# Input-projection phase: adaLN modulation sums moved from TensorE to VectorE, with the token schedule, load order and low-part split assignment reworked

A Trainium2 kernel in Tile, reviewed for correctness before it was run.

## The reference

~~~python
import jax, jax.numpy as jnp
from jax import lax
import numpy as np
D_MODEL = 1024
BATCH = 1
SEQ = 256
DEPTH = 1
MLA_HEADS = 8
MLA_NOPE_DIM = 64
MLA_ROPE_DIM = 32
MLA_V_DIM = 64
MLA_Q_RANK = 256
MLA_KV_RANK = 128
MLA_WIDTH = MLA_HEADS * MLA_V_DIM
MOBA_HEADS = 8
MOBA_HEAD_DIM = 64
MOBA_WIDTH = MOBA_HEADS * MOBA_HEAD_DIM
MOBA_BLOCK = 256
MOBA_TOPK = 3
MOBA_Q_CHUNK = 16
ATTN_Q_BLOCK = 128
ROPE_THETA = 10000.0
EPS = 1e-6
N_BRANCHES = 2
IN_SIZES = (MLA_Q_RANK, MLA_KV_RANK, MLA_ROPE_DIM, MLA_WIDTH,
            MOBA_WIDTH, MOBA_WIDTH, MOBA_WIDTH, MOBA_WIDTH, N_BRANCHES * D_MODEL)
D_IN = MLA_Q_RANK + MLA_KV_RANK + MLA_ROPE_DIM + MLA_WIDTH + 4 * MOBA_WIDTH + N_BRANCHES * D_MODEL
kernel_name = "hybrid_mla_moba_gated_parallel"
def rms_norm(t, g):
    tf = t.astype(jnp.float32)
    tf = tf * lax.rsqrt(jnp.mean(tf * tf, axis=-1, keepdims=True) + EPS)
    return (tf * g.astype(jnp.float32)).astype(t.dtype)
def apply_rope(t, positions):
    half = t.shape[-1] // 2
    inv_freq = ROPE_THETA ** (-jnp.arange(half, dtype=jnp.float32) / half)
    ang = positions.astype(jnp.float32)[:, :, None, None] * inv_freq
    cos, sin = jnp.cos(ang), jnp.sin(ang)
    tf = t.astype(jnp.float32)
    t1, t2 = tf[..., :half], tf[..., half:]
    return jnp.concatenate([t1 * cos - t2 * sin, t2 * cos + t1 * sin], axis=-1).astype(t.dtype)
def split_cols(t, sizes):
    outs, start = [], 0
    for n in sizes:
        outs.append(t[..., start:start + n])
        start += n
    return outs
def causal_dense_attention(q, k, v, scale):
    B, S, H, _ = q.shape
    kpos = jnp.arange(S)
    def one_block(i):
        start = i * ATTN_Q_BLOCK
        qb = lax.dynamic_slice_in_dim(q, start, ATTN_Q_BLOCK, axis=1)
        s = jnp.einsum('bqhd,bkhd->bhqk', qb, k).astype(jnp.float32) * scale
        qpos = start + jnp.arange(ATTN_Q_BLOCK)
        s = jnp.where(kpos[None, :] <= qpos[:, None], s, -jnp.inf)
        p = jax.nn.softmax(s, axis=-1).astype(v.dtype)
        return jnp.einsum('bhqk,bkhd->bqhd', p, v)
    out = lax.map(one_block, jnp.arange(S // ATTN_Q_BLOCK))
    return out.transpose(1, 0, 2, 3, 4).reshape(B, S, H, v.shape[-1])
def moba_attention(q, k, v):
    B, S, H, dh = q.shape
    nb = -(-S // MOBA_BLOCK)
    n_top = min(MOBA_TOPK, nb)
    pad = nb * MOBA_BLOCK - S
    kp = jnp.pad(k, ((0, 0), (0, pad), (0, 0), (0, 0)))
    vp = jnp.pad(v, ((0, 0), (0, pad), (0, 0), (0, 0)))
    kb = kp.reshape(B, nb, MOBA_BLOCK, H, dh).transpose(0, 3, 1, 2, 4)
    vb = vp.reshape(B, nb, MOBA_BLOCK, H, dh).transpose(0, 3, 1, 2, 4)
    kmean = jnp.mean(kb.astype(jnp.float32), axis=3)
    scale = dh ** -0.5
    bi = jnp.arange(B)[:, None, None, None]
    hi = jnp.arange(H)[None, :, None, None]
    in_blk = jnp.arange(MOBA_BLOCK)
    blk_ids = jnp.arange(nb)
    n_sel = n_top * MOBA_BLOCK
    def one_chunk(i):
        start = i * MOBA_Q_CHUNK
        qc = lax.dynamic_slice_in_dim(q, start, MOBA_Q_CHUNK, axis=1)
        qpos = start + jnp.arange(MOBA_Q_CHUNK)
        own = start // MOBA_BLOCK
        gate = jnp.einsum('bqhd,bhnd->bhqn', qc.astype(jnp.float32), kmean)
        gate = jnp.where(blk_ids < own, gate, -jnp.inf)
        _, idx = lax.top_k(gate, n_top)
        valid = jnp.arange(n_top) < own
        k_sel = kb[bi, hi, idx]
        v_sel = vb[bi, hi, idx]
        s_sel = jnp.einsum('bqhd,bhqnkd->bhqnk', qc, k_sel).astype(jnp.float32) * scale
        s_sel = jnp.where(valid[:, None], s_sel, -jnp.inf)
        k_own = lax.dynamic_index_in_dim(kb, own, axis=2, keepdims=False)
        v_own = lax.dynamic_index_in_dim(vb, own, axis=2, keepdims=False)
        s_own = jnp.einsum('bqhd,bhkd->bhqk', qc, k_own).astype(jnp.float32) * scale
        kpos_own = own * MOBA_BLOCK + in_blk
        s_own = jnp.where(kpos_own[None, :] <= qpos[:, None], s_own, -jnp.inf)
        s = jnp.concatenate([s_sel.reshape(B, H, MOBA_Q_CHUNK, n_sel), s_own], axis=-1)
        p = jax.nn.softmax(s, axis=-1).astype(v.dtype)
        p_sel = p[..., :n_sel].reshape(B, H, MOBA_Q_CHUNK, n_top, MOBA_BLOCK)
        p_own = p[..., n_sel:]
        return (jnp.einsum('bhqnk,bhqnkd->bqhd', p_sel, v_sel)
                + jnp.einsum('bhqk,bhkd->bqhd', p_own, v_own))
    out = lax.map(one_chunk, jnp.arange(S // MOBA_Q_CHUNK))
    return out.transpose(1, 0, 2, 3, 4).reshape(B, S, H, dh)
def setup_inputs(seed: int = 0) -> dict:
    key = jax.random.key(seed)
    ks = jax.random.split(key, 20)
    def w(k, shape, fan_in, mult=1.0):
        return jax.random.normal(k, shape, jnp.float32) * (mult * fan_in ** -0.5)
    def gain(k, n):
        return 1.0 + 0.05 * jax.random.normal(k, (DEPTH, n), jnp.float32)
    x = jax.random.normal(ks[0], (BATCH, SEQ, D_MODEL), jnp.float32)
    c = jax.random.normal(ks[1], (BATCH, D_MODEL), jnp.float32)
    offset = jax.random.randint(ks[2], (BATCH, 1), 0, 1024, dtype=jnp.int32)
    positions = (offset + jnp.arange(SEQ, dtype=jnp.int32)[None, :]).astype(jnp.int32)
    return {
        "x": x,
        "c": c,
        "positions": positions,
        "w_ada": w(ks[3], (DEPTH, D_MODEL, 3 * D_MODEL), D_MODEL, 0.5),
        "b_ada": 0.01 * jax.random.normal(ks[4], (DEPTH, 3 * D_MODEL), jnp.float32),
        "g_pre": gain(ks[5], D_MODEL),
        "g_post": gain(ks[6], D_MODEL),
        "w_in": w(ks[7], (DEPTH, D_MODEL, D_IN), D_MODEL),
        "g_q_lat": gain(ks[8], MLA_Q_RANK),
        "w_uq": w(ks[9], (DEPTH, MLA_Q_RANK, MLA_HEADS * (MLA_NOPE_DIM + MLA_ROPE_DIM)), MLA_Q_RANK),
        "g_kv_lat": gain(ks[10], MLA_KV_RANK),
        "w_ukv": w(ks[11], (DEPTH, MLA_KV_RANK, MLA_HEADS * (MLA_NOPE_DIM + MLA_V_DIM)), MLA_KV_RANK),
        "w_o_mla": w(ks[12], (DEPTH, MLA_WIDTH, D_MODEL), MLA_WIDTH),
        "w_o_moba": w(ks[13], (DEPTH, MOBA_WIDTH, D_MODEL), MOBA_WIDTH),
        "b_merge": 0.01 * jax.random.normal(ks[14], (DEPTH, N_BRANCHES * D_MODEL), jnp.float32),
        "w_out": w(ks[15], (DEPTH, D_MODEL, D_MODEL), D_MODEL),
    }
def reference(x, c, positions, w_ada, b_ada, g_pre, g_post, w_in, g_q_lat, w_uq,
              g_kv_lat, w_ukv, w_o_mla, w_o_moba, b_merge, w_out):
    B, S, D = x.shape
    for l in range(DEPTH):
        mod = jax.nn.silu(c) @ w_ada[l] + b_ada[l]
        shift, scale, gate = jnp.split(mod, 3, axis=-1)
        h = rms_norm(x, g_pre[l]) * (1 + scale[:, None, :]) + shift[:, None, :]
        proj = h @ w_in[l]
        (q_lat, kv_lat, k_rope, z_mla, q_mb, k_mb, v_mb, z_mb,
         merge_logits) = split_cols(proj, IN_SIZES)
        q = (rms_norm(q_lat, g_q_lat[l]) @ w_uq[l]).reshape(B, S, MLA_HEADS, MLA_NOPE_DIM + MLA_ROPE_DIM)
        q_nope, q_pe = q[..., :MLA_NOPE_DIM], q[..., MLA_NOPE_DIM:]
        kv = (rms_norm(kv_lat, g_kv_lat[l]) @ w_ukv[l]).reshape(B, S, MLA_HEADS, MLA_NOPE_DIM + MLA_V_DIM)
        k_nope, v_mla = kv[..., :MLA_NOPE_DIM], kv[..., MLA_NOPE_DIM:]
        q_pe = apply_rope(q_pe, positions)
        k_pe = apply_rope(k_rope[:, :, None, :], positions)
        q_full = jnp.concatenate([q_nope, q_pe], axis=-1)
        k_full = jnp.concatenate([k_nope, jnp.broadcast_to(k_pe, (B, S, MLA_HEADS, MLA_ROPE_DIM))], axis=-1)
        o_mla = causal_dense_attention(q_full, k_full, v_mla,
                                       (MLA_NOPE_DIM + MLA_ROPE_DIM) ** -0.5).reshape(B, S, MLA_WIDTH)
        y_mla = (o_mla * jax.nn.silu(z_mla)) @ w_o_mla[l]
        qm = apply_rope(q_mb.reshape(B, S, MOBA_HEADS, MOBA_HEAD_DIM), positions)
        km = apply_rope(k_mb.reshape(B, S, MOBA_HEADS, MOBA_HEAD_DIM), positions)
        vm = v_mb.reshape(B, S, MOBA_HEADS, MOBA_HEAD_DIM)
        o_mb = moba_attention(qm, km, vm).reshape(B, S, MOBA_WIDTH)
        y_mb = (o_mb * jax.nn.silu(z_mb)) @ w_o_moba[l]
        gates = jax.nn.sigmoid(merge_logits + b_merge[l])
        g_a, g_b = jnp.split(gates, 2, axis=-1)
        y = (g_a * y_mla + g_b * y_mb) @ w_out[l]
        x = x + gate[:, None, :] * rms_norm(y, g_post[l])
    return x
_drawn_inputs = setup_inputs
def setup_inputs(seed=0):
    import zlib
    import numpy as np
    out = dict(_drawn_inputs(seed))
    spreads = {}
    factors = {'b_ada': 4.086, 'g_post': 3.644, 'g_q_lat': 8.0, 'g_kv_lat': 4.383, 'b_merge': 8.0}
    for name, (base, spread) in spreads.items():
        noise = np.random.default_rng([zlib.crc32(name.encode()), seed]).standard_normal(out[name].shape)
        drawn = base * np.exp(spread * noise) if base else spread * noise
        out[name] = __import__('jax').numpy.asarray(drawn.astype(out[name].dtype))
    for name, factor in factors.items():
        out[name] = (out[name] * factor).astype(out[name].dtype)
    return out
~~~

## The kernel before

This version passed the check below.

~~~python
import math
from contextlib import ExitStack
import numpy as np
import concourse.bass as bass
import concourse.tile as tile
from concourse import mybir
from concourse._compat import with_exitstack
FT = mybir.dt.float32
FR = mybir.dt.float32r
I32 = mybir.dt.int32
AF = mybir.ActivationFunctionType
OP = mybir.AluOpType
AX = mybir.AxisListType
PSUM = bass.MemoryType.PSUM
P = 128
D = 1024
S = 256
H = 8
KT = D // P
EPS = 1e-6
N1 = 1536
NL = 416
MAGIC = 1.5 * 2.0 ** 23
ORDER = ([("g", 8 + i) for i in range(3)] + [("b", i) for i in range(4)] + [("g", i) for i in range(11, 16)]
         + [("a", 0), ("g", 0), ("a", 1), ("g", 1), ("a", 2), ("g", 2), ("a", 3)] + [("g", i) for i in range(3, 8)])
LOADS = "a00 a01 w00 w01 a10 a11 p " + " ".join(f"w{j}0 w{j}1 a{j + 1}0 a{j + 1}1" for j in range(1, 7)) + " w70 w71 m"
START = "A E T B H s F d h s d s d"
STEP = "s P0q P0k P0v P1q A d E s P1k P1v d P2q T B H F h s d P2k P2v"
LAST = "P0v P1v P2v V P0q P0k P1q P2q P1k P2k"
POOL_LOW = [(17, 1), (18, 1), (19, 1), (20, 1), (21, 1), (22, 1), (23, 1), (24, 1), (25, 1), (27, 1), (28, 1), (29, 1), (30, 0), (30, 1), (31, 1), (32, 1), (33, 1), (36, 1), (37, 1), (38, 1), (39, 0), (39, 1), (40, 1), (41, 0), (41, 1), (42, 1), (43, 1), (44, 1), (45, 1), (46, 1), (47, 1), (48, 1), (49, 1), (50, 1), (51, 1), (52, 1), (53, 1), (54, 1), (55, 1)]
def _cut(v, bits):
    m, e = np.frexp(v)
    return float(np.ldexp(np.floor(np.ldexp(m, bits)), int(e) - bits))
SIN = [float(np.float32((-1.0) ** i / math.factorial(2 * i + 1))) for i in range(10)]
_TP = 2.0 * np.pi
_C1 = _cut(_TP, 12)
_C2 = _cut(_TP - _C1, 12)
_C3 = float(np.float32(_TP - _C1 - _C2))
@with_exitstack
def hybrid_layer_kernel(ctx: ExitStack, tc: tile.TileContext, x, cols, pos, cst, gpost, bgate,
                        wada, wadag, win1, winl, win2, wuq, wukv, wo, wout, out):
    nc = tc.nc
    sb = ctx.enter_context(tc.tile_pool(name="sb", bufs=1))
    rg = ctx.enter_context(tc.tile_pool(name="rg", bufs=3))
    wk = ctx.enter_context(tc.tile_pool(name="wk", bufs=2))
    ps = ctx.enter_context(tc.tile_pool(name="ps", bufs=2, space=PSUM))
    mm = nc.tensor.matmul
    act = nc.scalar.activation
    V = nc.vector
    G = nc.gpsimd
    last_ins = {}
    def ordered(eng, f, *a, **k):
        if eng in last_ins:
            with tc.issue_after(last_ins[eng]):
                r = f(*a, **k)
        else:
            r = f(*a, **k)
        last_ins[eng] = r.ins
        return r
    def bank(tag):
        return ps.tile([P, 512], FT, name=tag)
    xs = sb.tile([P, 2, D], FT, name="xs", tag="xk")
    colt = sb.tile([P, 51], FT, name="colt")
    cstt = sb.tile([P, 416], FT, name="cstt")
    post = sb.tile([P, 2], I32, name="post")
    nc.sync.dma_start(xs[:, 0, :], x[0:P, :])
    nc.sync.dma_start(colt, cols)
    nc.sync.dma_start(xs[:, 1, :], x[P:S, :])
    dl = [nc.sync.dma_start(cstt[:, :160], cst[:, :160]).ins]
    invf = cstt[:, 0:32]
    ident = cstt[:, 32:160]
    mask = cstt[:, 160:416]
    c_col, bsh, bsc, gpre = colt[:, 0:8], colt[:, 8:16], colt[:, 16:24], colt[:, 24:32]
    gq, gkv, bm = colt[:, 32:34], colt[:, 34:35], colt[:, 35:51]
    raws, got, w1s, w2s = {}, {}, {}, {}
    RAW, RING = 5, 5
    def raw(key, src, c0, c1):
        if key not in raws:
            raws[key] = rg.tile([P, 2048], FT, name="raw", bufs=RAW)
            held[0] += 1
        with tc.issue_after(dl[-1]):
            dl.append(nc.sync.dma_start(raws[key][:, c0:c1], src[:, c0:c1]).ins)
        got[key] = c1
    ones = sb.tile([P, P], FT, name="ones")
    G.memset(ones, 1.0)
    onesr = sb.tile([P, P], FR, name="onesr")
    G.tensor_copy(onesr, ones)
    mhalf = sb.tile([P, 4], FT, name="mhalf")
    G.memset(mhalf, -0.5)
    bmh = sb.tile([P, 16], FT, name="bmh")
    sc = sb.tile([P, 8], FT, name="sc")
    scp = sb.tile([P, KT, 32], FT, name="scp", tag="vg")
    G.memset(scp, 0.0)
    act(sc, c_col, AF.Tanh, scale=0.5)
    V.scalar_tensor_tensor(sc, sc, 1.0, c_col, op0=OP.add, op1=OP.mult)
    V.tensor_scalar(sc, sc, 0.5, None, op0=OP.mult)
    V.tensor_copy(scp[:, :, 0], sc)
    V.tensor_scalar(bsc, bsc, 1.0, None, op0=OP.add)
    V.tensor_scalar(bmh, bm, 0.5, None, op0=OP.mult)
    posf = sb.tile([P, 2], FT, name="posf")
    ssin = sb.tile([P, 2, 2, 32], FT, name="ssin")
    cos = sb.tile([P, 2, 32], FT, name="cos")
    def rope_tables():
        work = wk.tile([P, 4, 2, 2, 32], FT, name="angles", tag="sq", bufs=1)
        ang, kk, tmp = (work[:, i] for i in range(3))
        r, k, u = ang[:, 1], kk[:, 1], tmp[:, 1]
        G.tensor_copy(posf, post)
        for t in range(2):
            G.tensor_scalar(r[:, t], invf, posf[:, t:t + 1], None, op0=OP.mult)
        for step in (2.0 ** 24, 2.0 ** 12, 1.0):
            G.tensor_scalar(k, r, float(1.0 / _TP), MAGIC * step, op0=OP.mult, op1=OP.add)
            G.tensor_scalar(k, k, MAGIC * step, None, op0=OP.subtract)
            for cc in (_C1, _C2, _C3):
                G.tensor_scalar(u, k, cc, None, op0=OP.mult)
                G.tensor_tensor(r, r, u, op=OP.subtract)
        G.tensor_scalar(u, r, 0.0, -2.0, op0=OP.max, op1=OP.mult)
        G.tensor_tensor(u, u, r, op=OP.add)
        G.tensor_scalar(ang[:, 0], u, float(np.float32(np.pi / 2)), None, op0=OP.add)
        G.tensor_tensor(kk, ang, ang, op=OP.mult)
        G.tensor_scalar(tmp, kk, SIN[-1], SIN[-2], op0=OP.mult, op1=OP.add)
        for cc in SIN[-3::-1]:
            G.tensor_tensor(tmp, tmp, kk, op=OP.mult)
            G.tensor_scalar(tmp, tmp, cc, None, op0=OP.add)
        G.tensor_tensor(ang, tmp, ang, op=OP.mult)
        G.tensor_copy(cos, ang[:, 0])
        G.tensor_copy(ssin[:, :, 1, :], ang[:, 1])
        G.tensor_scalar(ssin[:, :, 0, :], ang[:, 1], -1.0, None, op0=OP.mult)
    ROW, COL = 0, 256
    rws = {}
    def ada_rows(j):
        r = raws["ada", j].rearrange("p (k n) -> p k n", k=KT)
        assert got["ada", j] == 2048
        for k in range(KT):
            g = 32 * (k % 4)
            ordered("T", mm, bR[g:g + 32, ROW:ROW + 256], scp[:, k], r[:, k], start=(k < 4), stop=(k >= 4),
                    skip_group_check=True)
        release()
    def ada_evac(j):
        rws[j] = wk.tile([P, 256], FT, name="rws", tag="acc", bufs=2)
        ordered("A", act, rws[j], bR[:, ROW:ROW + 256], AF.Copy)
    def ada_cols(j):
        r = rws.pop(j)
        for i in range(2):
            ordered("T", mm, bR[:, COL + 8 * i + j:COL + 1 + 8 * i + j], r[:, i * P:(i + 1) * P], ones[:, 0:1],
                    start=False, stop=True, skip_group_check=True)
    def ada_ab(j):
        ab = hab[j] = wk.tile([P, 2], FT, name="ab", bufs=2)
        ordered("V", V.scalar_tensor_tensor, ab[:, 1:2], bR[:, COL + 8 + j:COL + 9 + j], bsc[:, j:j + 1],
                gpre[:, j:j + 1], op0=OP.add, op1=OP.mult)
        ordered("V", V.tensor_tensor, ab[:, 0:1], bR[:, COL + j:COL + 1 + j], bsh[:, j:j + 1], op=OP.add)
    stream = [(("w", j), win1[j], N1, 2) for j in range(KT)]
    stream += [(("l", i), winl[i], 4 * NL, 1) for i in range(2)]
    stream += [(("f", 0), win2[0], 2048, 1), (("f", 1), win2[1], 2048, 1), (("uq",), wuq, 1536, 1),
               (("ukv",), wukv, 1024, 1)]
    stream += [(("f", i), win2[i], 2048, 1) for i in range(2, 12)]
    stream += [(("o" + "ba"[i // 2], i % 2), wo[i], 2048, 1) for i in range(4)]
    stream += [(("out", i // 2, i % 2), wout[i], 2048, 1) for i in range(4)]
    def ada_part(j, h):
        return (("ada", j), wada[j], 1024 * h, 1024 * h + 1024)
    def w_part(j, h):
        cuts = ((0, 1024), (1024, N1))[h]
        return (("w", j), win1[j]) + cuts
    loads = []
    for t in LOADS.split():
        if t in 'pm':
            loads.append(t)
            continue
        loads.append((ada_part if t[0] == 'a' else w_part)(int(t[1]), int(t[2])))
    splits, order = [], []
    for key, src, n, parts in stream:
        if key[0] != "w":
            loads.append((key, src, 0, n))
        if key == ("out", 0, 0):
            order.append(("gate", 0))
            splits += [(("gate", 0), ("gate",), 0, a, a + 512) for a in (0, 512)]
        size = 2 * NL if key[0] == "l" else 1024
        for i, c0 in enumerate(range(0, n, size)):
            m = min(size, n - c0)
            order.append(key + (i,))
            cut = size // 2
            splits += [(key + (i,), key, c0, a, e) for a, e in ((0, min(cut, m)), (cut, m)) if a < m]
        if key[0] == "f" and key[1] >= 8:
            loads.append((("g", key[1] - 8), wadag[key[1] - 8], 0, 2048))
    held, finished = [0], set()
    def pump():
        while loads and (loads[0] in ('p', 'm') or held[0] < RAW or loads[0][0] in raws):
            if loads[0] in ('p', 'm'):
                with tc.issue_after(dl[-1]):
                    dl.append((nc.sync.dma_start(post, pos) if loads.pop(0) == 'p' else nc.sync.dma_start(mask, cst[:, 160:])).ins)
                continue
            raw(*loads.pop(0))
    def release():
        held[0] -= 1
        pump()
    def split_one():
        if not splits:
            return False
        u, key, c0, a, b = splits[0]
        if key not in raws or got.get(key, 2048) < c0 + b:
            return False
        if a == 0:
            i = order.index(u)
            if i >= RING and order[i - RING] not in finished:
                return False
            w1s[u] = rg.tile([P, 1024], FR, name="w1", bufs=RING)
            w2s[u] = rg.tile([P, 1024], FR, name="w2", bufs=RING)
        splits.pop(0)
        r = raws[key][:, c0 + a:c0 + b]
        w = key[0] == "w"
        free = lambda eng, f, *a, **k: f(*a, **k)
        o = ordered if w else free
        if u == ("w", 0, 0) and a == 0:
            o("V", V.tensor_copy, w1s[u][:, a:b], r)
        else:
            o("A", act, w1s[u][:, a:b], r, AF.Copy)
        rel = key != ("gate",) and (not splits or splits[0][1] != key)
        if w:
            subs.append((u, key, a, b, r, rel))
            return True
        eng = "G" if (order.index(u), a // 512) in POOL_LOW else "V"
        free(eng, dict(V=V, G=G)[eng].tensor_tensor, w2s[u][:, a:b], r, w1s[u][:, a:b], op=OP.subtract)
        if rel:
            release()
        return True
    subs = []
    def sub_one():
        u, key, a, b, r, rel = subs.pop(0)
        ordered("V", V.tensor_tensor, w2s[u][:, a:b], r, w1s[u][:, a:b], op=OP.subtract)
        if rel:
            release()
    def split_ahead():
        while split_one():
            pass
    def weights(u, k=None):
        while any(x[0] == u for x in splits):
            assert split_one(), u
        w = w1s[u], w2s[u]
        if k is None:
            return w
        return tuple(x.rearrange("p (k n) -> p k n", k=k) for x in w)
    def done_with(*us):
        finished.update(us)
        split_ahead()
    pump()
    xnT = sb.tile([P, KT, S], FT, name="xnT", tag="big0")
    ss = sb.tile([P, 2], FT, name="ss")
    rs = sb.tile([P, 2], FT, name="rs")
    scr = xnT.rearrange("p k n -> p (k n)")[:, 0:D]
    xn = {}
    bV = [bank("pv") for _ in range(2)]
    for _ in range(12):
        mm(bV[0][:, :P], ones, ones, start=True, stop=True)
    for t in range(2):
        act(scr, xs[:, t, :], AF.Square, accum_out=ss[:, t:t + 1])
    bR = bank("tr")
    for t in range(2):
        V.tensor_scalar(rs[:, t:t + 1], ss[:, t:t + 1], 1.0 / D, EPS, op0=OP.mult, op1=OP.add)
        pw = G.tensor_tensor(rs[:, t:t + 1], rs[:, t:t + 1], mhalf[:, 0:1], op=OP.pow)
        xn[t] = wk.tile([P, D], FT, name="xn", tag="xn", bufs=2)
        ordered("V", V.tensor_scalar, xn[t], xs[:, t, :], rs[:, t:t + 1], None, op0=OP.mult)
        for g in range(2):
            b = bank(("acc", "sc")[g])
            for i in range(4):
                c0 = (4 * g + i) * P
                nc.tensor.transpose(b[:, i * P:(i + 1) * P], xn[t][:, c0:c0 + P], ident)
            dst, src = xnT[:, 4 * g:4 * g + 4, t * P:(t + 1) * P], b.rearrange("p (k n) -> p k n", k=4)
            if g == 0:
                act(dst, src, AF.Copy)
            else:
                ordered("V", V.tensor_copy, dst, src)
    h1 = sb.tile([P, KT, S], FR, name="h1", tag="hy1")
    h2 = sb.tile([P, KT, S], FR, name="h2", tag="hy2")
    bQ = [bank("acc") for _ in range(2)]
    bK = [bank("sc") for _ in range(2)]
    accs = [(bQ[0], 0, 0, 512, 0), (bQ[1], 1, 0, 512, 0), (bK[0], 0, 512, 512, 0), (bK[1], 1, 512, 512, 0),
            (bV[0], 0, 0, 512, 1), (bV[1], 1, 0, 512, 1)]
    hfs, hab = {}, {}
    def h_act(j):
        hfs[j] = wk.tile([P, S], FT, name="hf", tag="hf", bufs=2)
        ab = hab[j]
        ordered("A", act, h1[:, j], xnT[:, j], AF.Identity, scale=ab[:, 1:2], bias=ab[:, 0:1])
    def h_full(j):
        ab = hab[j]
        ordered("A", act, hfs[j], xnT[:, j], AF.Identity, scale=ab[:, 1:2], bias=ab[:, 0:1])
    def h_low(j):
        ordered("V", V.tensor_tensor, h2[:, j], hfs.pop(j), h1[:, j], op=OP.subtract)
    def proj(j, which, lst, hard=True):
        for b, t, o, n, u in lst:
            w1, w2 = w1s["w", j, u], w2s["w", j, u]
            assert not any(x[0] == ("w", j, u) and x[3] < o + n and o < x[4] for x in splits)
            assert which < 2 or not any(x[0] == ("w", j, u) and x[2] < o + n and o < x[3] for x in subs)
            ha, wa = ((h1, w1), (h2, w1), (h1, w2))[which]
            m = (ordered if hard else lambda e, f, *a, **k: f(*a, **k))("T", mm, b[:, :n], ha[:, j, t * P:(t + 1) * P], wa[:, o:o + n],
                   start=(j == 0 and which == 0),
                   stop=(j == KT - 1 and which == 2), skip_group_check=True)
        return m.ins
    def tokens(j, toks):
        for t in toks.split():
            if t == "s":
                if splits[0][1][0] == "w":
                    assert split_one(), splits[0]
            elif t == "d":
                if subs:
                    sub_one()
            elif t[0] == "P":
                proj(j, int(t[1]), dict(q=accs[:2], k=accs[2:4], v=accs[4:])[t[2]])
            elif t == "V":
                vevac()
            elif j + 1 < KT:
                dict(A=ada_rows, E=ada_evac, T=ada_cols, B=ada_ab, H=h_act, F=h_full, h=h_low)[t](j + 1)
    tokens(-1, START)
    with tc.issue_after(pw.ins):
        rope_tables()
    for j in range(KT - 1):
        tokens(j, STEP)
        finished.update((("w", j, 0), ("w", j, 1)))
    vbt = sb.tile([P, 2, 512], FT, name="vbt", tag="vg")
    vb = [vbt[:, t] for t in range(2)]
    vlast = []
    def vevac():
        for t in range(2):
            vlast.append(ordered("A", act, vb[t], bV[t], AF.Copy).ins)
    tokens(KT - 1, LAST)
    assert splits[0][1][0] != "w" and not subs and len(vlast) == 2
    finished.update((("w", KT - 1, 0), ("w", KT - 1, 1)))
    split_ahead()
    tg = [sb.tile([P, 8, S], FT, name=f"tg{i}") for i in range(2)]
    sz = {}
    fcount = [0]
    def F():
        i = fcount[0]
        if i >= 24:
            return
        fcount[0] += 1
        key = ("f", i // 2, i % 2)
        w1, w2 = weights(key, KT)
        b = bank("acc" if i else "pv")
        o = b[:, :S]
        for k in range(KT):
            mm(o, w1[:, k], h1[:, k], start=(k == 0), stop=False)
            mm(o, w1[:, k], h2[:, k], start=False, stop=False)
            mm(o, w2[:, k], h1[:, k], start=False, stop=(k == KT - 1))
        done_with(key)
        kind, m = ORDER[i]
        if kind == "g":
            act(tg[m // 8][:, m % 8], o, AF.Tanh, scale=0.5, bias=bmh[:, m:m + 1])
        else:
            th = wk.tile([P, S], FT, name="th", bufs=2)
            act(th, o, AF.Tanh, scale=0.5)
            z = wk.tile([P, S], FT, name="sz", bufs=5)
            V.scalar_tensor_tensor(z, th, 1.0, o, op0=OP.add, op1=OP.mult)
            sz[kind, m] = z
    def rope_nat(b, t, n, fs, dst, eng):
        hd = n // 2
        src = b.rearrange("p (h a f) -> p h a f", a=2, f=hd)
        dst = dst.rearrange("p (h a f) -> p h a f", a=2, f=hd)
        nh = src.shape[1]
        cb = cos[:, t, None, None, ::fs].to_broadcast([P, nh, 2, hd])
        m2 = wk.tile([P, nh, 2, hd], FT, name="m2", tag="m2", bufs=2)
        V.tensor_tensor(dst, src, cb, op=OP.mult)
        for i in range(2):
            sn = ssin[:, t, i, None, ::fs].to_broadcast([P, nh, hd])
            V.tensor_tensor(m2[:, :, i], src[:, :, 1 - i], sn, op=OP.mult)
        eng.tensor_tensor(dst, dst, m2, op=OP.add)
    m0 = sb.tile([P, 2, 4, P], FT, name="m0", tag="qm")
    km1 = sb.tile([P, 4, S], FR, name="km1", tag="km")
    mop = {}
    va = [sb.tile([P, 512], FT, name=f"va{t}") for t in range(2)]
    rr = {}
    def moba_rope(w, t):
        b = (bQ, bK)[w][t]
        if w not in rr:
            rr[w] = wk.tile([P, 2, 512], FT, name="rr", tag="xn", bufs=2)
        r = rr[w][:, t]
        rope_nat(b, t, 64, 1, r, G)
    def moba_tr(w, t):
        b = bank("tr")
        for i in range(4):
            nc.tensor.transpose(b[:, i * P:(i + 1) * P], rr[w][:, t, i * P:(i + 1) * P], ident)
        src = b.rearrange("p (k n) -> p k n", k=4)
        if t == 0:
            act(m0[:, w], src, AF.Copy)
        if w:
            if t == 0:
                mop["k2"] = wk.tile([P, 4, S], FR, name="km2", tag="xn", bufs=2)
            d1, d2 = (x[:, :, t * P:(t + 1) * P] for x in (km1, mop["k2"]))
        elif t:
            mop["q1"], mop["q2"] = d1, d2 = [wk.tile([P, 4, P], FR, name=f"qm{i}", tag="acc", bufs=2) for i in range(2)]
        if w or t:
            act(d1, src, AF.Copy)
            V.tensor_tensor(d2, src, d1, op=OP.subtract)
    ssl = sb.tile([P, 4], FT, name="ssl")
    rsl = sb.tile([P, 4], FT, name="rsl")
    qlat = [sb.tile([P, 256], FT, name=f"qlat{t}") for t in range(2)]
    kvlat = [sb.tile([P, P], FT, name=f"kvlat{t}") for t in range(2)]
    kpe = sb.tile([P, 2, 32], FT, name="kpe")
    qpe = sb.tile([P, 2, 256], FT, name="qpe")
    a0 = sb.tile([96, 2, H, P], FT, name="a0", tag="xk")
    ak1 = sb.tile([96, H, S], FR, name="ak1", tag="big0")
    aop = {}
    ql1 = sb.tile([P, 2, S], FR, name="ql1")
    ql2 = sb.tile([P, 2, S], FR, name="ql2")
    kl1 = sb.tile([P, S], FR, name="kl1")
    kl2 = sb.tile([P, S], FR, name="kl2")
    bA = []
    def lat_mm():
        bA.extend(bank("tr") for _ in range(2))
        for i in range(4):
            key = ("l", i // 2, i % 2)
            w1, w2 = (w[:, :2 * NL].rearrange("p (k n) -> p k n", k=2) for w in weights(key))
            for k in range(2):
                for t in range(2):
                    kk = 2 * i + k
                    o, ha, hb = bA[t][:, :NL], h1[:, kk, t * P:(t + 1) * P], h2[:, kk, t * P:(t + 1) * P]
                    mm(o, ha, w1[:, k], start=(kk == 0), stop=False)
                    mm(o, hb, w1[:, k], start=False, stop=False)
                    mm(o, ha, w2[:, k], start=False, stop=(kk == KT - 1))
            done_with(key)
    def lat_stats():
        sq = wk.tile([P, 512], FT, name="sq", tag="sq", bufs=1)
        for t in range(2):
            act(sq[:, :256], bA[t][:, 0:256], AF.Square, accum_out=ssl[:, 2 * t:2 * t + 1])
            act(sq[:, 256:384], bA[t][:, 256:384], AF.Square, accum_out=ssl[:, 2 * t + 1:2 * t + 2])
        V.tensor_scalar(rsl[:, 0:4:2], ssl[:, 0:4:2], 1.0 / 256, EPS, op0=OP.mult, op1=OP.add)
        V.tensor_scalar(rsl[:, 1:4:2], ssl[:, 1:4:2], 1.0 / 128, EPS, op0=OP.mult, op1=OP.add)
        G.tensor_tensor(rsl, rsl, mhalf, op=OP.pow)
    def lat_evac():
        for t in range(2):
            rope_nat(bA[t][:, 384:416], t, 32, 2, kpe[:, t], V)
            act(qlat[t], bA[t][:, 0:256], AF.Copy, scale=rsl[:, 2 * t:2 * t + 1])
            act(kvlat[t], bA[t][:, 256:384], AF.Copy, scale=rsl[:, 2 * t + 1:2 * t + 2])
    def lat_tr():
        b = bank("tr")
        for t in range(2):
            for i in range(2):
                nc.tensor.transpose(b[:, i * S + t * P:i * S + (t + 1) * P], qlat[t][:, i * P:(i + 1) * P], ident)
        qlf = wk.tile([P, 2, S], FT, name="qlf", tag="sq", bufs=1)
        for i in range(2):
            act(qlf[:, i], b[:, i * S:(i + 1) * S], AF.Copy, scale=gq[:, i:i + 1])
        act(ql1, qlf, AF.Copy)
        V.tensor_tensor(ql2, qlf, ql1, op=OP.subtract)
        b = bank("tr")
        for t in range(2):
            nc.tensor.transpose(b[:, t * P:(t + 1) * P], kvlat[t], ident)
            nc.tensor.transpose(b[0:32, S + t * P:S + (t + 1) * P], kpe[:, t], ident)
        klf = wk.tile([P, S], FT, name="klf", tag="sq", bufs=1)
        act(klf, b[:, 0:S], AF.Copy, scale=gkv)
        act(kl1, klf, AF.Copy)
        V.tensor_tensor(kl2, klf, kl1, op=OP.subtract)
        src = b[0:32, S:2 * S]
        aop["q"] = rg.tile([96, 2, H, P], FR, name="raw", bufs=RAW)
        aop["k2"] = rg.tile([96, H, S], FR, name="raw", bufs=RAW)
        pe = slice(64, 96)
        act(a0[pe, 1, 0], src[:, 0:P], AF.Copy)
        act(ak1[pe, 0], src, AF.Copy)
        V.tensor_tensor(aop["k2"][pe, 0], src, ak1[pe, 0], op=OP.subtract)
        for x, n, e in ((a0[:, 1], P, "G"), (ak1, S, "V"), (aop["k2"], S, "G")):
            dict(V=V, G=G)[e].tensor_copy(x[pe, 1:H], x[pe, 0:1].to_broadcast([32, H - 1, n]))
    def q_evac(dst, src):
        q1, q2 = aop["q"][:, 0], aop["q"][:, 1]
        p, hs = dst
        V.tensor_copy(a0[p, 0, hs], src[:, :, 0:P])
        act(q1[p, hs], src[:, :, P:S], AF.Copy)
        V.tensor_tensor(q2[p, hs], src[:, :, P:S], q1[p, hs], op=OP.subtract)
    def k_evac(dst, src):
        p, hs = dst
        V.tensor_copy(a0[p, 1, hs], src[:, :, 0:P])
        act(ak1[p, hs], src, AF.Copy)
        V.tensor_tensor(aop["k2"][p, hs], src, ak1[p, hs], op=OP.subtract)
    def nope_evac(f, b, m):
        for i in range(2):
            src = b[i * 64:(i + 1) * 64, :].rearrange("p (g n) -> p g n", g=2)
            f((slice(0, 64), slice(2 * m + i, 2 * m + i + 3, 2)), src)
    def uq_pe():
        w1, w2 = (w.rearrange("p (k n) -> p k n", n=256) for w in weights(("uq", 1)))
        b = bank("pv")
        for t in range(2):
            o = b[:, t * 256:(t + 1) * 256]
            for k in range(2):
                lq1, lq2 = ql1[:, k, t * P:(t + 1) * P], ql2[:, k, t * P:(t + 1) * P]
                mm(o, lq1, w1[:, k], start=(k == 0), stop=False)
                mm(o, lq1, w2[:, k], start=False, stop=False)
                mm(o, lq2, w1[:, k], start=False, stop=(k == 1))
        done_with(("uq", 1))
        for t in range(2):
            rope_nat(b[:, t * 256:(t + 1) * 256], t, 32, 2, qpe[:, t], G)
    def uq_nope(g):
        w1, w2 = weights(("uq", 0), 2)
        b = bank("pv")
        for i in range(2):
            c0 = (2 * g + i) * P
            o = b[:, i * S:(i + 1) * S]
            for k in range(2):
                mm(o, w1[:, k, c0:c0 + P], ql1[:, k], start=(k == 0), stop=False)
                mm(o, w1[:, k, c0:c0 + P], ql2[:, k], start=False, stop=False)
                mm(o, w2[:, k, c0:c0 + P], ql1[:, k], start=False, stop=(k == 1))
        if g:
            done_with(("uq", 0))
        nope_evac(q_evac, b, 2 * g)
    def qpe_tr():
        b = bank("tr")
        for g in range(2):
            for t in range(2):
                nc.tensor.transpose(b[:, g * S + t * P:g * S + (t + 1) * P], qpe[:, t, g * P:(g + 1) * P], ident)
        for i in range(4):
            q_evac((slice(64, 96), slice(i, i + 5, 4)), b[32 * i:32 * i + 32, :].rearrange("p (g n) -> p g n", g=2))
    def ukv_nope(g):
        w1, w2 = weights(("ukv", 0))
        b = bank("pv")
        for i in range(2):
            c0 = (2 * g + i) * P
            o = b[:, i * S:(i + 1) * S]
            mm(o, w1[:, c0:c0 + P], kl1, start=True, stop=False)
            mm(o, w1[:, c0:c0 + P], kl2, start=False, stop=False)
            mm(o, w2[:, c0:c0 + P], kl1, start=False, stop=True)
        nope_evac(k_evac, b, 2 * g)
    def ukv_v(t):
        w1, w2 = weights(("ukv", 0))
        b = bank("pv")
        k1, k2 = kl1[:, t * P:(t + 1) * P], kl2[:, t * P:(t + 1) * P]
        mm(b, k1, w1[:, 512:1024], start=True, stop=False)
        mm(b, k1, w2[:, 512:1024], start=False, stop=False)
        mm(b, k2, w1[:, 512:1024], start=False, stop=True)
        if t:
            done_with(("ukv", 0))
        act(va[t], b, AF.Copy)
    u1, u2 = {}, {}
    pt, pTt = {}, {}
    sct = {}
    def scores(br, h):
        scale = (96.0 if br == "a" else 64.0) ** -0.5
        if br == "a":
            heads = [h]
            q0, k0 = a0[:, 0], a0[:, 1]
            view = lambda x, i: x[:, i]
        else:
            heads = [h, h + 1] if h % 2 == 0 else []
            q0, k0 = m0[:, 0], m0[:, 1]
            view = lambda x, i: x[64 * (i % 2):64 * (i % 2) + 64, i // 2]
        for i in heads:
            sct[i] = bank("sc")
        for i in heads:
            mm(sct[i][:, 0:P], view(q0, i), view(k0, i), start=True, stop=True)
        if br == "b":
            ops = [(mop["q1"], km1), (mop["q2"], km1), (mop["q1"], mop["k2"])]
        else:
            q1, q2 = aop["q"][:, 0], aop["q"][:, 1]
            ops = [(q1, ak1), (q2, ak1), (q1, aop["k2"])]
        for n, (q, k) in enumerate(ops):
            for i in heads:
                mm(sct[i][:, P:3 * P], view(q, i), view(k, i), start=(n == 0), stop=(n == len(ops) - 1))
        b = sct.pop(h)
        p = wk.tile([P, 384], FT, name="p", tag="p", bufs=3)
        mx = wk.tile([P, 2], FT, name="mx", bufs=3)
        sm = wk.tile([P, 2], FT, name="sm", bufs=3)
        for t in range(2):
            a, e = (0, P) if t == 0 else (P, 3 * P)
            V.tensor_tensor_reduce(p[:, a:e], b[:, a:e], mask[:, (1 - t) * P:], scale=1.0, scalar=-3e38,
                                   op0=OP.add, op1=OP.max, accum_out=mx[:, t:t + 1])
        V.tensor_scalar(mx, mx, -scale, None, op0=OP.mult)
        for t in range(2):
            a, e = (0, P) if t == 0 else (P, 3 * P)
            act(p[:, a:e], p[:, a:e], AF.Exp, scale=scale, bias=mx[:, t:t + 1], accum_out=sm[:, t:t + 1])
        V.reciprocal(sm, sm)
        for t in range(2):
            a, e = (0, P) if t == 0 else (P, 3 * P)
            V.tensor_scalar(p[:, a:e], p[:, a:e], sm[:, t:t + 1], None, op0=OP.mult)
        pt[br, h] = p
    def p_tr(br, h):
        p = pt.pop((br, h))
        b = bank("tr")
        for i in range(3):
            nc.tensor.transpose(b[:, i * P:(i + 1) * P], p[:, i * P:(i + 1) * P], ident)
        pT = wk.tile([P, 384], FT, name="pT", bufs=4)
        act(pT, b[:, :384], AF.Copy)
        pTt[br, h] = pT
    def pv(br, m):
        v = va if br == "a" else vb
        b = bank("pv")
        for i in range(2):
            h = 2 * m + i
            mm(b[64 * i:64 * i + 64, 0:S], v[0][:, h * 64:h * 64 + 64], pTt[br, h][:, 0:S], start=True, stop=False,
               skip_group_check=True)
        for i in range(2):
            h = 2 * m + i
            mm(b[64 * i:64 * i + 64, P:S], v[1][:, h * 64:h * 64 + 64], pTt[br, h][:, S:384], start=False, stop=True,
               skip_group_check=True)
        if br not in u1:
            t1, t2 = ("qm", "km") if br == "a" else ("u1", "u2")
            u1[br] = sb.tile([P, 4, S], FR, name="u1" + br, tag=t1)
            u2[br] = sb.tile([P, 4, S], FR, name="u2" + br, tag=t2)
        u = wk.tile([P, S], FT, name="u", bufs=2)
        V.tensor_tensor(u, b[:, :S], sz[br, m], op=OP.mult)
        act(u1[br][:, m], u, AF.Copy)
        V.tensor_tensor(u2[br][:, m], u, u1[br][:, m], op=OP.subtract)
    gt = {}
    def ada_gate(i):
        r = raws["g", i].rearrange("p (k n) -> p k n", k=2)
        if "acc" not in gt:
            gt["acc"] = sb.tile([P, D], FT, name="gacc", tag="vg")
        a = gt["acc"]
        for k in range(2):
            kk = 2 * i + k
            if kk == 0:
                V.tensor_scalar(a, r[:, k], sc[:, 0:1], None, op0=OP.mult)
            else:
                V.scalar_tensor_tensor(a, r[:, k], sc[:, kk:kk + 1], a, op0=OP.mult, op1=OP.add)
        release()
        if i == 3:
            G.tensor_tensor(a[0:1], a[0:1], gt["b"], op=OP.add)
            raws["gate",] = a
    def ada_gate_load():
        gt["post"] = wk.tile([P, D], FT, name="gpt", tag="xn", bufs=2)
        gt["b"] = wk.tile([1, D], FT, name="bgt", tag="xn", bufs=2)
        nc.sync.dma_start(gt["post"], bass.AP(tensor=gpost.tensor, offset=gpost.offset, ap=[[0, P], [1, D]]))
        nc.sync.dma_start(gt["b"], bgate)
    def ada_gate_out():
        gg = gt["gg"] = gt["post"]
        g1, g2 = weights(("gate", 0))
        for i in range(2):
            c = slice(i * 512, i * 512 + 512)
            b = bank("pv")
            mm(b, onesr, g1[:, c], start=True, stop=False)
            mm(b, onesr, g2[:, c], start=False, stop=True)
            V.tensor_tensor(gg[:, c], b, gg[:, c], op=OP.mult)
        done_with(("gate", 0))
    def oproj(br, m):
        key = ("o" + br, m // 4, m // 2 % 2)
        w1, w2 = weights(key, 4)
        b = bank("pv" if br == "a" and m % 2 else "acc")
        c0 = (m % 2) * P
        o = b[:, :S]
        for k in range(4):
            mm(o, w1[:, k, c0:c0 + P], u1[br][:, k], start=(k == 0), stop=False)
            mm(o, w1[:, k, c0:c0 + P], u2[br][:, k], start=False, stop=False)
            mm(o, w2[:, k, c0:c0 + P], u1[br][:, k], start=False, stop=(k == 3))
        if m % 2:
            done_with(key)
        if br == "b":
            V.scalar_tensor_tensor(tg[1][:, m], tg[1][:, m], 1.0, o, op0=OP.add, op1=OP.mult)
            return
        yy = wk.tile([P, S], FT, name="yy", tag="hf", bufs=2)
        V.scalar_tensor_tensor(yy, tg[0][:, m], 1.0, o, op0=OP.add, op1=OP.mult)
        V.tensor_tensor(yy, yy, tg[1][:, m], op=OP.add)
        act(y1[:, m], yy, AF.Copy)
        G.tensor_tensor(y2[:, m], yy, y1[:, m], op=OP.subtract)
    fillers = [F] * 24 + [lambda m=m: oproj("b", m) for m in range(8)]
    def fill(n=1):
        for _ in range(n):
            if fillers:
                fillers.pop(0)()
    lat_mm()
    for w in range(2):
        for t in range(2):
            moba_rope(w, t)
    fill()
    lat_stats()
    lat_evac()
    moba_tr(0, 0)
    moba_tr(0, 1)
    lat_tr()
    fill()
    moba_tr(1, 0)
    moba_tr(1, 1)
    fill()
    uq_pe()
    scores("b", 0)
    fill()
    uq_nope(0)
    scores("b", 1)
    uq_nope(1)
    p_tr("b", 0)
    scores("b", 2)
    p_tr("b", 1)
    pv("b", 0)
    fill()
    ukv_nope(0)
    scores("b", 3)
    p_tr("b", 2)
    fill()
    ukv_nope(1)
    ukv_v(0)
    qpe_tr()
    ukv_v(1)
    heads = [("b", h) for h in range(4, 8)] + [("a", h) for h in range(8)]
    prev = ("b", 3)
    done = []
    for n, hd in enumerate(heads):
        scores(*hd)
        fill()
        if done:
            pv(*done.pop(0))
        p_tr(*prev)
        if prev[1] % 2 == 1:
            done.append((prev[0], prev[1] // 2))
        prev = hd
        if n % 4:
            fill()
        if n == 5:
            ada_gate_load()
        if 6 <= n < 10:
            ada_gate(n - 6)
    if done:
        pv(*done.pop(0))
    fill(2)
    p_tr(*prev)
    fill(1)
    pv("a", 3)
    fill(8)
    y1 = sb.tile([P, 8, S], FR, name="y1", tag="hy1")
    y2 = sb.tile([P, 8, S], FR, name="y2", tag="hy2")
    for m in range(8):
        oproj("a", m)
    ada_gate_out()
    xr = sb.tile([P, 2, D], FT, name="xr", tag="xk")
    for t in range(2):
        nc.sync.dma_start(xr[:, t, :], x[t * P:(t + 1) * P, :])
    ygt = sb.tile([P, 2, D], FT, name="ygt", tag="big0")
    yg = [ygt[:, t] for t in range(2)]
    sq = wk.tile([P, 512], FT, name="sq", tag="sq", bufs=1)
    s4 = sb.tile([P, 6], FT, name="s4")
    r4 = sb.tile([P, 2], FT, name="r4")
    part = {}
    def out_part(t, c0, n, b):
        i = part.setdefault(t, 0)
        part[t] += 1
        c = slice(c0, c0 + n)
        r = r4[:, t:t + 1]
        s1 = s4[:, 3 * t + i:3 * t + i + 1]
        act(sq[:, :n], b[:, :n], AF.Square, accum_out=s1)
        if i == 0:
            V.tensor_scalar(r, s1, 1.0 / D, 16.0 * EPS, op0=OP.mult, op1=OP.add)
        else:
            V.scalar_tensor_tensor(r, s1, 1.0 / D, r, op0=OP.mult, op1=OP.add)
        end = c0 + n == D
        if end:
            G.tensor_tensor(r, r, mhalf[:, 0:1], op=OP.pow)
        V.tensor_tensor(yg[t][:, c], b[:, :n], gt["gg"][:, c], op=OP.mult)
        if end:
            for a, e in ((0, 384), (384, 768), (768, D)) if t else ((0, 512), (512, D)):
                V.scalar_tensor_tensor(yg[t][:, a:e], yg[t][:, a:e], r, xr[:, t, a:e], op0=OP.mult, op1=OP.add)
                nc.sync.dma_start(out[t * P:(t + 1) * P, a:e], yg[t][:, a:e])
    def out_mm(nh, kg, t, b, c0, n):
        for k in range(4):
            w1, w2 = (w[:, k % 2, c0:c0 + n] for w in weights(("out", nh, kg, k // 2), 2))
            ya, yb = (y[:, 4 * kg + k, t * P:(t + 1) * P] for y in (y1, y2))
            mm(b[:, :n], ya, w1, start=(kg == 0 and k == 0), stop=False)
            mm(b[:, :n], ya, w2, start=False, stop=False)
            mm(b[:, :n], yb, w1, start=False, stop=(kg == 1 and k == 3))
            if t and k % 2 and c0 + n == 512:
                done_with(("out", nh, kg, k // 2))
    banks = [bank("sc") for _ in range(2)]
    for kg in range(2):
        for t in range(2):
            out_mm(0, kg, t, banks[t], 0, 512)
            if kg:
                out_part(t, 0, 512, banks[t])
    for t, c0, n, tag in ((0, 0, 512, "tr"), (1, 0, 256, "tr"), (1, 256, 256, "pv")):
        b = bank(tag)
        for kg in range(2):
            out_mm(1, kg, t, b, c0, n)
        out_part(t, 512 + c0, n, b)
_C_INS = ["cols", "pos", "cst", "gpost", "bgate", "wada", "wadag", "win1", "winl", "win2", "wuq", "wukv", "wo", "wout"]
def _constants():
    f = (np.float32(10000.0) ** (-np.arange(32, dtype=np.float32) / np.float32(32))).astype(np.float32)
    c = np.zeros((P, 416), np.float32)
    c[:, 0:32] = f
    c[:, 32:160] = np.eye(P, dtype=np.float32)
    i = np.arange(P)
    c[:, 288:416] = np.where(i[None, :] <= i[:, None], 0.0, -1e30)
    return c
def _layout(x, c, positions, w_ada, b_ada, g_pre, g_post, w_in, g_q_lat, w_uq, g_kv_lat, w_ukv,
            w_o_mla, w_o_moba, b_merge, w_out):
    A = np.ascontiguousarray
    def col(v):
        return v.reshape(-1, P).T
    def rows(w):
        return w.reshape(-1, P, w.shape[1])
    wa, wi = w_ada[0], w_in[0]
    cols = np.concatenate([col(c[0]), col(b_ada[0][:2 * D]), col(g_pre[0]), col(g_q_lat[0]),
                           col(g_kv_lat[0]), col(b_merge[0])], axis=1)
    ss = np.stack([rows(wa[:, :D]).reshape(KT, P, KT, P), rows(wa[:, D:2 * D]).reshape(KT, P, KT, P)], axis=3)
    wada = ss.transpose(2, 1, 0, 3, 4).reshape(KT, P, 2048)
    wadag = rows(wa[:, 2 * D:]).reshape(4, 2, P, D).transpose(0, 2, 1, 3).reshape(4, P, 2048)
    win1 = rows(np.concatenate([wi[:, 928:1952], wi[:, 1952:2464]], axis=1))
    winl = rows(wi[:, :NL]).reshape(2, 4, P, NL).transpose(0, 2, 1, 3).reshape(2, P, 4 * NL)
    first = dict(a=416, b=2464, g=2976)
    w2c = np.concatenate([wi[:, first[k] + m * P:first[k] + (m + 1) * P] for k, m in ORDER], axis=1)
    win2 = rows(w2c).reshape(KT, P, 12, 2, P).transpose(2, 1, 3, 0, 4).reshape(12, P, 2048)
    uq = w_uq[0].reshape(2, P, H, 96)
    wuq = np.concatenate([uq[..., :64].transpose(1, 0, 2, 3).reshape(P, 1024),
                          uq[..., 64:].transpose(1, 0, 2, 3).reshape(P, 512)], axis=1)
    uk = w_ukv[0].reshape(P, H, P)
    wukv = np.concatenate([uk[..., :64].reshape(P, 512), uk[..., 64:].reshape(P, 512)], axis=1)
    wo = np.stack([rows(w_o_moba[0]), rows(w_o_mla[0])], axis=0).reshape(2, 4, P, 2, 2, 256)
    wo = wo.transpose(0, 3, 2, 4, 1, 5).reshape(4, P, 2048)
    wout = rows(w_out[0]).reshape(2, 4, P, 2, 512).transpose(3, 0, 2, 1, 4).reshape(4, P, 2048)
    d = dict(x=x[0], cols=cols, pos=positions[0].reshape(2, P).T, cst=_constants(), gpost=g_post[0][None],
             bgate=b_ada[0][None, 2 * D:], wada=wada, wadag=wadag, win1=win1, winl=winl, win2=win2, wuq=wuq,
             wukv=wukv, wo=wo, wout=wout)
    return {k: A(v) for k, v in d.items()}
def kernel(**inputs):
    import concourse.bacc as _bacc
    from concourse.bass_utils import run_bass_kernel_spmd as _run
    arrays = {f"in_{k}_dram": v for k, v in _layout(**{k: np.asarray(v) for k, v in inputs.items()}).items()}
    nc = _bacc.Bacc("TRN2", target_bir_lowering=False, num_devices=1)
    args = [nc.dram_tensor(k, v.shape, mybir.dt.from_np(v.dtype), kind="ExternalInput").ap()
            for k, v in arrays.items()]
    args.append(nc.dram_tensor("out_0_dram", (S, D), FT, kind="ExternalOutput").ap())
    with tile.TileContext(nc, schedule_with_timeline_sim=True) as tc:
        hybrid_layer_kernel(tc, *args)
    r = _run(nc, [arrays], core_ids=[0])
    return r.results[0]["out_0_dram"].reshape(1, S, D)
~~~

## The change

The modulation for chunks 1 to 7 no longer uses eight fp32 matmuls per chunk. VectorE multiplies each weight block by a per-partition silu(c) scalar and adds it up in a PSUM bank, two blocks per `c` token, and one ones-matmul per half then folds the partitions. The column sums get their own bank `bC`. Low-part subtractions of the first projection are shared between VectorE and GpSimd through `LOW`, later ones all go to VectorE, and the positions load first so that the rope tables can start early.

~~~diff
--- before.py
+++ after.py
@@ -22,13 +22,14 @@
 NL = 416
 MAGIC = 1.5 * 2.0 ** 23
 ORDER = ([("g", 8 + i) for i in range(3)] + [("b", i) for i in range(4)] + [("g", i) for i in range(11, 16)]
          + [("a", 0), ("g", 0), ("a", 1), ("g", 1), ("a", 2), ("g", 2), ("a", 3)] + [("g", i) for i in range(3, 8)])
-LOADS = "a00 a01 w00 w01 a10 a11 p " + " ".join(f"w{j}0 w{j}1 a{j + 1}0 a{j + 1}1" for j in range(1, 7)) + " w70 w71 m"
-START = "A E T B H s F d h s d s d"
-STEP = "s P0q P0k P0v P1q A d E s P1k P1v d P2q T B H F h s d P2k P2v"
+LOADS = "p a00 a01 w00 w01 a10 a11 " + " ".join(f"w{j}0 w{j}1 a{j + 1}0 a{j + 1}1" for j in range(1, 7)) + " w70 w71 m"
+START = "A E T B s H s F d h d s d c c"
+STEP = "c c s P0q P0k s P0v P1q d s d P1k P1v T c B d c H F P2q P2k h P2v"
 LAST = "P0v P1v P2v V P0q P0k P1q P2q P1k P2k"
-POOL_LOW = [(17, 1), (18, 1), (19, 1), (20, 1), (21, 1), (22, 1), (23, 1), (24, 1), (25, 1), (27, 1), (28, 1), (29, 1), (30, 0), (30, 1), (31, 1), (32, 1), (33, 1), (36, 1), (37, 1), (38, 1), (39, 0), (39, 1), (40, 1), (41, 0), (41, 1), (42, 1), (43, 1), (44, 1), (45, 1), (46, 1), (47, 1), (48, 1), (49, 1), (50, 1), (51, 1), (52, 1), (53, 1), (54, 1), (55, 1)]
+LOW = "VVV GGV GGV GGV GGG GGG GGG GGG".split()
+POOL_LOW = []
 def _cut(v, bits):
     m, e = np.frexp(v)
     return float(np.ldexp(np.floor(np.ldexp(m, bits)), int(e) - bits))
 SIN = [float(np.float32((-1.0) ** i / math.factorial(2 * i + 1))) for i in range(10)]
@@ -124,31 +125,45 @@
         G.tensor_tensor(ang, tmp, ang, op=OP.mult)
         G.tensor_copy(cos, ang[:, 0])
         G.tensor_copy(ssin[:, :, 1, :], ang[:, 1])
         G.tensor_scalar(ssin[:, :, 0, :], ang[:, 1], -1.0, None, op0=OP.mult)
-    ROW, COL = 0, 256
     rws = {}
     def ada_rows(j):
         r = raws["ada", j].rearrange("p (k n) -> p k n", k=KT)
         assert got["ada", j] == 2048
         for k in range(KT):
             g = 32 * (k % 4)
-            ordered("T", mm, bR[g:g + 32, ROW:ROW + 256], scp[:, k], r[:, k], start=(k < 4), stop=(k >= 4),
+            ordered("T", mm, bR[g:g + 32, 0:256], scp[:, k], r[:, k], start=(k < 4), stop=(k >= 4),
                     skip_group_check=True)
         release()
     def ada_evac(j):
         rws[j] = wk.tile([P, 256], FT, name="rws", tag="acc", bufs=2)
-        ordered("A", act, rws[j], bR[:, ROW:ROW + 256], AF.Copy)
+        ordered("A", act, rws[j], bR[:, 0:256], AF.Copy)
+    chain = [(j, n) for j in range(1, KT) for n in range(4)]
+    def ada_pair(j, n):
+        r = raws["ada", j].rearrange("p (k n) -> p k n", k=KT)
+        assert got["ada", j] >= 512 * n + 512
+        a = bR[:, 0:256]
+        for k in (2 * n, 2 * n + 1):
+            dst = a
+            if k == KT - 1:
+                dst = rws[j] = wk.tile([P, 256], FT, name="rws", tag="acc", bufs=2)
+            if k == 0:
+                ordered("V", V.tensor_scalar, dst, r[:, k], sc[:, k:k + 1], None, op0=OP.mult)
+            else:
+                ordered("V", V.scalar_tensor_tensor, dst, r[:, k], sc[:, k:k + 1], a, op0=OP.mult, op1=OP.add)
+        if n == 3:
+            release()
     def ada_cols(j):
         r = rws.pop(j)
         for i in range(2):
-            ordered("T", mm, bR[:, COL + 8 * i + j:COL + 1 + 8 * i + j], r[:, i * P:(i + 1) * P], ones[:, 0:1],
-                    start=False, stop=True, skip_group_check=True)
+            ordered("T", mm, bC[:, 8 * i + j:1 + 8 * i + j], r[:, i * P:(i + 1) * P], ones[:, 0:1],
+                    start=True, stop=True)
     def ada_ab(j):
         ab = hab[j] = wk.tile([P, 2], FT, name="ab", bufs=2)
-        ordered("V", V.scalar_tensor_tensor, ab[:, 1:2], bR[:, COL + 8 + j:COL + 9 + j], bsc[:, j:j + 1],
+        ordered("V", V.scalar_tensor_tensor, ab[:, 1:2], bC[:, 8 + j:9 + j], bsc[:, j:j + 1],
                 gpre[:, j:j + 1], op0=OP.add, op1=OP.mult)
-        ordered("V", V.tensor_tensor, ab[:, 0:1], bR[:, COL + j:COL + 1 + j], bsh[:, j:j + 1], op=OP.add)
+        ordered("V", V.tensor_tensor, ab[:, 0:1], bC[:, j:1 + j], bsh[:, j:j + 1], op=OP.add)
     stream = [(("w", j), win1[j], N1, 2) for j in range(KT)]
     stream += [(("l", i), winl[i], 4 * NL, 1) for i in range(2)]
     stream += [(("f", 0), win2[0], 2048, 1), (("f", 1), win2[1], 2048, 1), (("uq",), wuq, 1536, 1),
                (("ukv",), wukv, 1024, 1)]
@@ -224,9 +239,12 @@
         return True
     subs = []
     def sub_one():
         u, key, a, b, r, rel = subs.pop(0)
-        ordered("V", V.tensor_tensor, w2s[u][:, a:b], r, w1s[u][:, a:b], op=OP.subtract)
+        if LOW[u[1]][2 * u[2] + (a > 0)] == "V":
+            ordered("V", V.tensor_tensor, w2s[u][:, a:b], r, w1s[u][:, a:b], op=OP.subtract)
+        else:
+            G.tensor_tensor(w2s[u][:, a:b], r, w1s[u][:, a:b], op=OP.subtract)
         if rel:
             release()
     def split_ahead():
         while split_one():
@@ -251,9 +269,9 @@
     for _ in range(12):
         mm(bV[0][:, :P], ones, ones, start=True, stop=True)
     for t in range(2):
         act(scr, xs[:, t, :], AF.Square, accum_out=ss[:, t:t + 1])
-    bR = bank("tr")
+    bR, bC = bank("tr"), bank("tr")
     for t in range(2):
         V.tensor_scalar(rs[:, t:t + 1], ss[:, t:t + 1], 1.0 / D, EPS, op0=OP.mult, op1=OP.add)
         pw = G.tensor_tensor(rs[:, t:t + 1], rs[:, t:t + 1], mhalf[:, 0:1], op=OP.pow)
         xn[t] = wk.tile([P, D], FT, name="xn", tag="xn", bufs=2)
@@ -305,13 +323,15 @@
             elif t[0] == "P":
                 proj(j, int(t[1]), dict(q=accs[:2], k=accs[2:4], v=accs[4:])[t[2]])
             elif t == "V":
                 vevac()
+            elif t == "c":
+                if chain:
+                    ada_pair(*chain.pop(0))
             elif j + 1 < KT:
                 dict(A=ada_rows, E=ada_evac, T=ada_cols, B=ada_ab, H=h_act, F=h_full, h=h_low)[t](j + 1)
     tokens(-1, START)
-    with tc.issue_after(pw.ins):
-        rope_tables()
+    rope_tables()
     for j in range(KT - 1):
         tokens(j, STEP)
         finished.update((("w", j, 0), ("w", j, 1)))
     vbt = sb.tile([P, 2, 512], FT, name="vbt", tag="vg")
~~~

## The check

The check is the build for the chip, then a run in the instruction-level simulator with its race detector on. The run must end, and the outputs must be finite and agree with the reference within bounds. The ways it can end:

A. it passes
B. a data race: two accesses to the same memory (SBUF, PSUM or DRAM) that nothing orders, a PSUM bank conflict among them
C. a semaphore race: a wait that different increments can meet, or an increment or clear that is not ordered with a wait and can change what the wait sees
D. deadlock or hang: instructions wait on each other for ever, whether the build finds the cycle, the simulator stops, or the run times out
E. NaN or inf turns up in an output or on the way
F. wrong values: finite, but they differ from the reference by more than the check allows
G. a read of memory that was never written or still holds another tile's data, or an access out of bounds
H. the build refuses the kernel: no space, an operand or instruction that the hardware rules do not allow, or a check of the builder such as low-precision accumulation
I. the chip stops the program with an error

## The review, before the run

**Chain bookkeeping (most intricate, least trust).**
- `chain` has 28 entries. `START` takes (1,0) and (1,1).
- Each `STEP` begins `c c`, which takes (j+1,2) and (j+1,3), so `rws[j+1]` exists before `T` pops it. Its later two `c` tokens take (j+2,0) and (j+2,1).
- The calls total 2+7·4=30. The last two find the chain empty and `if chain` absorbs them.
- `rws` has two slots and one live tile: each is consumed by `T` before the next chunk's k=7 writes another.

**Raw ring, `RAW = 5`.**
- The first `pump` loads a0 w0 a1 w1 a2. `ada_rows(0)` releases a0 for w2, and the third `d` releases w0 for a3.
- Step 0 releases a1 (w3 enters), then w1 (a4 enters). Step 1 brings in w4 and a5, step 2 w5 and a6, step 3 w6 and a7, step 4 w7, the mask and l0.
- Block a(j+2) is therefore resident before step j's third `c`, so `assert got["ada", j] >= 512 * n + 512` holds.
- `release()` comes after the last reader is emitted, for both the n==3 pair and the last sub of a chunk.

**Split rings, `RING = 5`.**
- Each chunk has three splits; `STEP` has three `s` and three `d`, `START` four `s` and three `d`.
- (w,2,1) has index 5 and needs (w,0,0), finished after step 0. (w,7,1) has index 15 and needs (w,5,0), finished after step 5. Every `assert split_one()` passes, and `subs` is empty at `LAST`.
- P2 of chunk j needs that chunk's subs, all emitted in the previous step.
- `LOW` has eight words of three letters. The index `2 * u[2] + (a > 0)` gives 0, 1 and 2.

**Deadlock.** Ordering edges and first writes per tag all follow code order. In that order no tag exceeds its slots in the input-projection phase, so there the earliest unscheduled instruction can always proceed. GpSimd subs are outside `ordered`, which adds no edge. Dropping `issue_after(pw.ins)` lets rope work precede the pow on Pool, which affects timing only.

**PSUM.**
- Tag `tr` has two slots, taken by `bR` and `bC`. The next `tr` tiles are in `lat_mm`, after `ada_pair(7,3)` and `ada_ab(7)`. Tags pv, acc, sc and tr still total eight banks.
- `bR[:, 0:256]` is written by PE for chunk 0 over all four quadrants, read by ACT, then used only by VectorE. Tile orders the ACT read before the first VectorE overwrite, and orders each read-after-write in the chain.
- Chunk j starts with `tensor_scalar` at k=0, which overwrites without reading. No matmul accumulates onto VectorE data.
- `bC` uses `start=True, stop=True` per column. The Trainium skill's page "PSUM — Partial Sum Buffer" says a starting matmul clears the bank's bits and leaves its data, so column j survives the start for column 8+j. `scores` and `uq_nope` already rely on this in one bank. Each group closes before the next opens, so the group check has nothing to reject.

**Operand rules.** `scalar_tensor_tensor` reads one PSUM tensor (`a`), one SBUF tensor and an SBUF pointer scalar. The same skill page allows one PSUM input and 4-byte PSUM writes, and everything here is fp32 starting at partition 0. The in-place output and input share one pattern element for element. GpSimd's `sub_one` touches only SBUF, with the dtypes `POOL_LOW` used before.

**Numerics and layout.**
- `wada` is [j, p, (k, i, n)], and `sc[:, k]` holds silu(c) at row k·128+p. Multiplying per k, adding and then folding partitions gives the same dot product in fp32.
- Column 8·i+j matches `ada_ab`, with shift at j and scale at 8+j.
- `rws` is fully written by the k=7 instruction. `scp` is used only for chunk 0, before `vbt` takes tag `vg`.

**Other.** The `p` load touches only `post`, and the tables depend on it by data. `POOL_LOW = []` sends the later subs to VectorE with no ordering edge.

The residual doubt is the new VectorE accumulation in PSUM and the denser ordered VectorE chain, but no line breaks a rule.

A 0.91, B 0.02, C 0.005, D 0.025, E 0.005, F 0.015, G 0.005, H 0.01, I 0.005.

Forecast: A

## The result

The version passed the check. It also gave the right result on a Trainium2 chip.

## Which parts matter

Each of these was run through the same check:

- the change without its part at lines 128 to 135 (from `ROW, COL = 0, 256`) of the kernel before: passed the check

## Why

The version passed the check. The one partial run also passed. It undoes the part that starts at `ROW, COL = 0, 256`, which puts `ROW:ROW + 256` back in the chunk-0 matmuls. Since `ROW` is 0, that is the same slice, so the run shows only that the rename is inert. The reasons below come from reading the code.

**Accumulator bank `bR`.** `ada_rows(0)` writes columns 0 to 255 on PE and `ada_evac(0)` reads them on ACT. After that only VectorE touches the bank. `START` puts `A E` before its closing `c c`, so Tile orders the ACT read before the first VectorE overwrite.
- Each chunk begins with the branch `if k == 0:`, a `tensor_scalar` that does not read `a`. Had k=0 also used `scalar_tensor_tensor` with `a`, every chunk would have carried the previous sums (not run).
- At k=7 `dst` becomes an SBUF tile, `rws[j]`. The ones-matmul in `ada_cols` reads that tile, because PE cannot read PSUM.

**Column bank `bC`.** The old columns shared `bR` and used `start=False`; the bits there had been cleared by the row matmuls with `start=(k < 4)`. No such matmul runs in `bC`, so its columns use `start=True, stop=True`. A start clears the bank's written bits but not its data, so column `j` keeps its value when column `8 + j` starts. With `start=False` kept in the new bank, the first write would have depended on bits left by whatever used the bank earlier (not run).

**PSUM slots.** `bR, bC = bank("tr"), bank("tr")` takes both `tr` slots. The next `tr` tiles in code order are in `lat_mm`, after `ada_pair(7, 3)` and the last `B`. A `tr` tile inside the steps, needed before those reads, would have waited on a slot still in use (not run).

**Trip counts.** The chain has 7·4 = 28 entries. `START` calls two and seven passes of `STEP` call four each, 30 in all; `if chain:` absorbs the last two.
- Pairs (j+1, 2) and (j+1, 3) run in the first two tokens of step j, before `T` pops `rws[j+1]`.
- Without the two calls in `START`, chunk 1 would reach `T` in step 0 half summed, and `rws.pop(j)` would fail at build (not run).

**Raw ring.** With `RAW = 5` the first loads are a0 w0 a1 w1 a2. `ada_rows(0)` frees one slot, and then the end of each chunk's chain and its third subtraction each free one. Block a(j+2) is resident before step j's third `c`. `release()` under `if n == 3:` follows the block's last reader.

**Split ring.** Each chunk has three splits, matched by three `s` and three `d` in `STEP`. Unit (w,2,1) has index 5 and waits for (w,0,0), which is finished after step 0. Unit (w,7,1), index 15, waits for (w,5,0), finished after step 5.

**GpSimd subtractions.** They carry no `ordered` edge, but their data edges remain: they read the raw tile and `w1s`, and the P2 matmuls read `w2s`. `proj` asserts that those subtractions have already been emitted.

**Numbers.** Multiplying by `sc[:, k:k + 1]`, adding over k and folding partitions with ones is the same dot product in fp32, with another order of addition.

The evidence does not test these parts one by one. It does not show the error margin or any time gained, and no failing variant is shown.

## On a chip

This version also gave the right result on a Trainium2 chip. The Trainium skill's page "PSUM — Partial Sum Buffer" says that the written bits a bank inherits from an earlier kernel persist across executes; here the code starts each `bC` column with `start=True`, and `bR` sees no matmul after VectorE begins to write it.

## The review in hindsight

The forecast was right. Two steps decided it. The first was the count "The calls total 2+7·4=30" against 28 chain entries, together with the walk of the five raw slots through the steps. The second was "No matmul accumulates onto VectorE data", which closes one hazard of putting a VectorE running sum into PSUM.

The `bC` argument also held: it separated clearing the bits from clearing the data, and it pointed to `scores` and `uq_nope`, which already use the same pattern in a version that passed.

The review opens by calling the chain bookkeeping "least trust" and, having walked it, ends with its remaining doubt on the VectorE accumulation in PSUM and the denser ordered chain. The deadlock paragraph is brief: it states that "no tag exceeds its slots" and leaves the count for most tags to other paragraphs or to the reader.

## What to carry to other kernels

When a sum moves from matmul accumulation to another engine, check that its first term overwrites, that no later matmul adds onto that engine's PSUM data, that the columns left on PE are still covered by a start once the matmul that used to clear the bits is gone, and that no such start lands in a bank and quadrant where another group is still accumulating. When a schedule is driven by token strings, count tokens against queue entries over all trips, and walk each ring with its real slot count. A partial run that restores an identical slice shows nothing about the rest of the change.
